# A change to a kernel

A Trainium2 kernel in Tile. Each change is traced through the code before it is run; then its result is given, and at the end why.

## The inputs

From the reference program:

~~~python
D_MODEL = 1024
BATCH = 1
SEQ = 256
DEPTH = 2
N_MIXERS = 2
N_HEADS = 8
HEAD_DIM = D_MODEL // N_HEADS
ATTN_WIDTH = N_HEADS * HEAD_DIM
BLOCK = 256
TOPK_BLOCKS = 3
QUERY_CHUNK = 32
CONV_WIDTH = 3
D_FF = int(math.ceil((8 * D_MODEL / 3) / 256) * 256)
N_ATTN_LAYERS = (DEPTH + 1) // 2
N_CONV_LAYERS = DEPTH // 2
EPS = 1e-6
kernel_name = "hybrid_moba_shortconv_adaln"
_drawn_inputs = setup_inputs
def setup_inputs(seed: int = 0) -> dict:
    key = jax.random.key(seed)
    ks = jax.random.split(key, 16)
    f32 = jnp.float32
    nrm = lambda k, shape, s: (jax.random.normal(k, shape, f32) * s)
    return {
        "x": nrm(ks[0], (BATCH, SEQ, D_MODEL), 1.0),
        "c": nrm(ks[1], (BATCH, D_MODEL), 1.0),
        "w_ada": nrm(ks[2], (DEPTH, D_MODEL, 6 * D_MODEL), 0.5 * D_MODEL ** -0.5),
        "b_ada": nrm(ks[3], (DEPTH, 6 * D_MODEL), 0.02),
        "norm_mix": 1.0 + nrm(ks[4], (DEPTH, D_MODEL), 0.02),
        "norm_ffn": 1.0 + nrm(ks[5], (DEPTH, D_MODEL), 0.02),
        "w_qkv": nrm(ks[6], (N_ATTN_LAYERS, D_MODEL, 3 * ATTN_WIDTH), D_MODEL ** -0.5),
        "w_o": nrm(ks[7], (N_ATTN_LAYERS, ATTN_WIDTH, D_MODEL), ATTN_WIDTH ** -0.5),
        "q_gain": 1.0 + nrm(ks[8], (N_ATTN_LAYERS, HEAD_DIM), 0.02),
        "k_gain": 1.0 + nrm(ks[9], (N_ATTN_LAYERS, HEAD_DIM), 0.02),
        "w_in": nrm(ks[10], (N_CONV_LAYERS, D_MODEL, 3 * D_MODEL), D_MODEL ** -0.5),
        "conv_w": nrm(ks[11], (N_CONV_LAYERS, CONV_WIDTH, D_MODEL), CONV_WIDTH ** -0.5),
        "w_out": nrm(ks[12], (N_CONV_LAYERS, D_MODEL, D_MODEL), D_MODEL ** -0.5),
        "w_gate_up": nrm(ks[13], (DEPTH, D_MODEL, 2 * D_FF), D_MODEL ** -0.5),
        "w_down": nrm(ks[14], (DEPTH, D_FF, D_MODEL), D_FF ** -0.5),
    }
def setup_inputs(seed=0):
    import zlib
    import numpy as np
    out = dict(_drawn_inputs(seed))
    spreads = {}
    factors = {'norm_mix': 4.619, 'norm_ffn': 6.491, 'q_gain': 8.0, 'k_gain': 8.0}
    for name, (base, spread) in spreads.items():
        noise = np.random.default_rng([zlib.crc32(name.encode()), seed]).standard_normal(out[name].shape)
        drawn = base * np.exp(spread * noise) if base else spread * noise
        out[name] = __import__('jax').numpy.asarray(drawn.astype(out[name].dtype))
    for name, factor in factors.items():
        out[name] = (out[name] * factor).astype(out[name].dtype)
    return out
~~~

## The kernel

This version passes the check below.

~~~python
from contextlib import ExitStack, nullcontext
import concourse.bass as bass
import concourse.tile as tile
from concourse import mybir
from concourse._compat import with_exitstack
from concourse.masks import make_identity
F32 = mybir.dt.float32
F32R = mybir.dt.float32r
BF16 = mybir.dt.bfloat16
AF = mybir.ActivationFunctionType
ALU = mybir.AluOpType
AX = mybir.AxisListType
P = 128
S = 256
D = 1024
KD = D // P
H = 8
HD = 128
DEPTH = 2
D_FF = 2816
KF = D_FF // P
CW = 256
EPS = 1e-6
MASKED = -1e30
SH_M, SC_M, G_M, SH_F, SC_F, G_F = range(6)
N_COLS = DEPTH * 48 + 58 + KD
@with_exitstack
def trunk_kernel(ctx: ExitStack, tc: tile.TileContext, out_in, x_t, cols_in, scale_in, shift_in, ada_in, qk_rows, kv_in,
                 o_in, in_in, gu_in, down_in, out_f):
    nc = tc.nc
    const = ctx.enter_context(tc.tile_pool(name="const", bufs=1))
    wpool = ctx.enter_context(tc.tile_pool(name="wpool", bufs=1))
    act = ctx.enter_context(tc.tile_pool(name="act", bufs=1))
    tmp = ctx.enter_context(tc.tile_pool(name="tmp", bufs=2))
    psum = ctx.enter_context(tc.tile_pool(name="psum", bufs=1, space=bass.MemoryType.PSUM))
    def ps_gemm(name):
        return psum.tile([P, 2, CW], F32, tag="gemm", name=name, bufs=4)
    def ps_misc(name):
        return psum.tile([P, 512], F32, tag="misc", name=name, bufs=2)
    def ps_alt2(name):
        return psum.tile([P, 2, CW], F32, tag="alt", name=name, bufs=2)
    def ps_alt(name):
        return psum.tile([P, 512], F32, tag="alt", name=name, bufs=2)
    cols = const.tile([P, N_COLS], F32, name="cols")
    nc.sync.dma_start(cols, cols_in)
    b_cols, v_cols, c_cols = cols[:, :DEPTH * 48], cols[:, DEPTH * 48:N_COLS - KD], cols[:, N_COLS - KD:]
    ident = const.tile([P, P], F32, name="ident")
    make_identity(nc, ident)
    one = const.tile([P, 1], F32, name="one")
    nc.vector.memset(one, 1.0)
    firsts = const.tile([P, 1], F32, name="firsts")
    nc.vector.memset(firsts, 0.0)
    for g in range(4):
        nc.vector.memset(firsts[32 * g:32 * g + 1], 1.0)
    inv_d = const.tile([P, 1], F32, name="inv_d")
    nc.vector.memset(inv_d, 1.0 / D)
    eps = const.tile([P, 1], F32, name="eps")
    nc.vector.memset(eps, EPS)
    causal = const.tile([P, P], F32, name="causal")
    nc.gpsimd.memset(causal, 0.0)
    nc.gpsimd.affine_select(out=causal, in_=causal, pattern=[[-1, P]], compare_op=ALU.is_ge, fill=MASKED, base=0,
                            channel_multiplier=1)
    mask_r = const.tile([P, P], F32R, name="mask_r")
    ident_r = const.tile([P, P], F32R, name="ident_r")
    sc = const.tile([P, KD], F32, name="sc")
    def load(src, n, name):
        wf = wpool.tile([P, 8, CW], F32, tag="wf", name=name, bufs=5)
        flat = wf.rearrange("p k c -> p (k c)")[:, :n]
        nc.sync.dma_start(flat, src)
        return flat
    lows, later = [], []
    def behind_of(ins):
        return tc.issue_after(ins) if ins is not None else nullcontext()
    def prep(src, nk, name, early=False, whole=False, hold=None):
        wf = load(src, nk * CW, "wf_" + name).rearrange("p (k c) -> p k c", c=CW)
        wh = wpool.tile([P, 8, CW], F32R, tag="wh", name="wh_" + name, bufs=3)
        wl = wpool.tile([P, 8, CW], F32R, tag="wl", name="wl_" + name, bufs=3)
        half = nk // 2
        for a, b in ((0, nk),) if whole else ((0, half), (half, nk)):
            def part(a=a, b=b):
                with tc.high_priority(400 if early and a == 0 else 0):
                    nc.scalar.activation(wh[:, a:b], wf[:, a:b], AF.Copy)
                    lows[:] = [nc.vector.tensor_sub(wl[:, a:b], wf[:, a:b], wh[:, a:b].bitcast(F32)).ins]
            if hold is None or a == 0:
                part()
            else:
                hold.append(part)
        return wh, wl
    mod = const.tile([P, DEPTH * 48], F32, name="mod")
    c_all = const.tile([P, D], F32, name="c_all")
    def ada_sum(dst, w, name):
        t = tmp.tile([P, D], F32, tag="prod", name="prod_" + name, bufs=1)
        nc.vector.scalar_tensor_tensor(t, w, 1.0, c_all, op0=ALU.mult, op1=ALU.mult, accum_out=dst)
    homes, behind, scaled = {}, [], []
    def landing(tag, n):
        t = both(tag, f"land_{tag}{n}")
        return [t[:, i, :2 * D] for i in range(2)]
    def at_home(pieces, tag):
        rooms = []
        for n, (_, *key) in enumerate(pieces):
            homes[tuple(key)] = (rooms, n, tag)
    def ada_piece(l, part, i):
        name = f"wa_{l}_{part}_{i}"
        if (l, part, i) in homes:
            rooms, n, tag = homes[l, part, i]
            if not rooms:
                rooms.extend(landing(tag, f"{l}{part}"))
            w = rooms[n % 2]
            nc.sync.dma_start(w, ada_in[l, part, i])
        else:
            w = load(ada_in[l, part, i], 2 * D, name)
        w = w.rearrange("p (n d) -> p n d", d=D)
        if (l, part, i) in homes:
            behind.append((l, part, i, w))
        else:
            last_shift = (l, part, i) == (0, SH_F, 3)
            with behind_of(lows[0] if (l, part) == (0, SH_F) else None), tc.high_priority(400 if last_shift else 0):
                ada_sums(l, part, i, w)
            ada_all_rows()
    SHARED = ((0, G_F), (1, SH_M), (1, SC_M), (1, G_M), (1, SC_F), (1, SH_F))
    def ada_sums(l, part, i, w):
        if (l, part) in SHARED:
            nc.vector.tensor_tensor(w, w, c_all.unsqueeze(1).to_broadcast([P, 2, D]), op=ALU.mult)
            scaled.append((l, part, i, w))
            return
        for n in range(2):
            ada_sum(mcol(l, part, 2 * i + n), w[:, n], f"{l}_{part}_{i}_{n}")
        ada_ends(l, part, i)
    def ada_rows(l, part, i, w):
        for n in range(2):
            nc.scalar.activation(w[:, n], w[:, n], AF.Copy, accum_out=mcol(l, part, 2 * i + n))
        ada_ends(l, part, i)
    def ada_all_rows():
        for args in scaled:
            ada_rows(*args)
        scaled.clear()
    def ada_ends(l, part, i):
        if i == 3:
            m = mod[:, l * 48 + part * KD:][:, :KD]
            nc.vector.tensor_add(m, m, b_cols[:, l * 48 + part * KD:][:, :KD])
            if part in (SC_M, SC_F):
                g = v_cols[:, (0 if part == SC_M else 16) + l * KD:][:, :KD]
                nc.vector.scalar_tensor_tensor(m, m, 1.0, g, op0=ALU.add, op1=ALU.mult)
    def mcol(l, part, k):
        i = l * 48 + part * KD + k
        return mod[:, i:i + 1]
    def ada_first(m):
        return tuple(wpool.tile([P, 8, CW], F32, tag="wf", name=f"wa0_{t}{m}", bufs=5)
                     .rearrange("p k c -> p (k c)").rearrange("p (n d) -> p n d", n=2) for t in ("sh", "sc"))
    def load_first(tiles, src, k):
        nc.sync.dma_start(tiles[:, k % 2], src[k])
    def first_rows(k, between=()):
        wf = wpool.tile([P, 8, CW], F32, tag="wf", name=f"wf_qk_{k}", bufs=5)
        flat = wf.rearrange("p k c -> p (k c)")
        n = D if k else D // 2
        nc.sync.dma_start(flat[:, :n], qk_rows[k][:, :n])
        for args in between:
            load_first(*args)
        nc.sync.dma_start(flat[:, n:D + D // 2], qk_rows[k][:, n:])
        return wf
    RAW = KD * (S + 2)
    def both(tag, name, dtype=F32):
        return act.tile([P, 2, {"a": KF * S + 16, "z": RAW, "h": KD * S}[tag]], dtype, tag=tag, name=name)
    def rows_of(t, nk):
        return t[:, :, :nk * S].rearrange("p c (k s) -> p c k s", s=S)
    def parts_of(t):
        return t[:, 0], t[:, 1]
    both("a", "first_a")
    xT = act.tile([P, KD, S], F32, name="xT")
    hs = parts_of(rows_of(both("h", "m0", F32R), KD))
    first_z = both("z", "first_z")
    x_tok = first_z[:, 0, :2 * D].rearrange("p (t d) -> p t d", d=D)
    for t in range(2):
        nc.sync.dma_start(x_tok[:, t], x_t[:, t])
    shifts, scales = ada_first(0)
    load_first(scales, scale_in, 0)
    load_first(shifts, shift_in, 0)
    wf = first_rows(0)
    qg = const.tile([P, 1], F32, name="qg")
    kg = v_cols[:, 57:58]
    def conv_col(j, k):
        return v_cols[:, 32 + j * KD + k:][:, :1]
    chunks = []
    def add(key, src, nk=KD):
        chunks.append(("w", key, src, nk))
    def ada(l, part):
        return [("a", l, part, i) for i in range(4)]
    def mix(adas, ws, skip=0):
        done = 0
        for i, w in enumerate(ws):
            chunks.append(w)
            want = (len(adas) * max(i + 1 - skip, 0)) // (len(ws) - skip)
            chunks.extend(adas[done:want])
            done = want
    def w(key, src, nk=KD):
        return ("w", key, src, nk)
    qkv = []
    for n, t in ((1, "k"), (2, "v")):
        for j in range(2 if t == "k" else 0, 4):
            qkv.append(w((t, j), kv_in[n * 4 + j - 6]))
    qkv += [w(("o", j), o_in[j]) for j in range(4)]
    adas = ada(0, G_M) + ada(0, SC_F) + ada(0, SH_F)
    for i, ch in enumerate(qkv):
        chunks.append(ch)
        chunks.extend(a for a, at in zip(adas, (2, 2, 2, 2, 4, 4, 4, 4, 7, 7, 8, 9)) if at == i)
    def ffn_chunks(l):
        gu, dn = [], []
        for j in range(KF // 2):
            gu.append(w(("g", l, j), gu_in[l, j]))
            gu.append(w(("u", l, j), gu_in[l, KF // 2 + j]))
        for j in range(4):
            for i, (a, n) in enumerate(((0, 8), (8, 8), (16, 6))):
                dn.append(w(("d", l, j, i), down_in[l, j][:, a * CW:(a + n) * CW], n))
        return gu, dn
    gu, dn = ffn_chunks(0)
    adas = ada(0, G_F) + ada(1, SH_M) + ada(1, SC_M)
    mix(adas, gu, 4)
    at_home(adas, "z")
    adas = ada(1, G_M) + ada(1, SC_F)
    mix(adas, dn)
    at_home(adas[2:], "h")
    cin = []
    for j in range(4):
        for n, t in ((1, "cg"), (2, "cu"), (0, "cb")):
            cin.append(w((t, j), in_in[n * 4 + j]))
    late = dict(zip((6, 8, 10, 12), ada(1, SH_F)))
    for i, ch in enumerate(cin + [w(("co", j), out_in[j]) for j in range(4)]):
        chunks.append(ch)
        if i in late:
            chunks.append(late[i])
    at_home(ada(1, SH_F), "a")
    gu, dn = ffn_chunks(1)
    mix(ada(1, G_F), gu, 4)
    at_home(ada(1, G_F), "z")
    mix([], dn)
    ready = {}
    pos = [0]
    order = [i for i, ch in enumerate(chunks) if ch[0] == "w"]
    place = {chunks[i][1]: n for n, i in enumerate(order)}
    AHEAD = 2
    first_two = [(t, l, 0) for t in "gu" for l in range(2)] + [("cg", 0), ("cu", 0)]
    def produce(upto, hold=None, put_off=False):
        while pos[0] < len(chunks) and pos[0] <= upto:
            ch = chunks[pos[0]]
            if ch[0] == "a":
                ada_piece(*ch[1:])
            else:
                due, behind[:] = list(behind), []
                ready[ch[1]] = prep(ch[2], ch[3], "_".join(map(str, ch[1])), ch[1] in first_two,
                                    in_one(*ch[1]), hold)
                def sums(due=due):
                    for args in due:
                        with behind_of(lows[0] if args[:3] == (0, G_F, 0) else None):
                            ada_sums(*args)
                    ada_all_rows()
                if hold is None and not put_off:
                    sums()
                else:
                    later.append(sums)
            pos[0] += 1
    def in_one(t, *at):
        return {"o": True, "g": 3 <= at[-1] < 10, "u": 3 <= at[-1] < 10, "d": len(at) > 1 and at[1] < 3,
                "cg": at[-1] >= 2, "cu": at[-1] >= 2, "cb": at[-1] >= 1}.get(t, False)
    def get(key, ahead=AHEAD):
        n = place[key]
        produce(order[min(n + ahead, len(order) - 1)])
        return ready.pop(key)
    def halves(t):
        return t.rearrange("p (a b) -> p a b" if len(t.shape) == 2 else "p o (a b) -> p o a b", a=2)
    def in_order(ps):
        return ps.rearrange("p (b a) -> p a b" if len(ps.shape) == 2 else "p o (b a) -> p o a b", a=2)
    def mm3(ps, lhs, rhs, first, last):
        (ah, al), (bh, bl) = lhs, (t.rearrange("p (a b) -> p b a", a=2) for t in rhs)
        ps = ps.rearrange("p (b a) -> p b a", a=2)
        nc.tensor.matmul(ps, ah, bh, start=first, stop=False, skip_group_check=True)
        nc.tensor.matmul(ps, ah, bl, start=False, stop=False, skip_group_check=True)
        nc.tensor.matmul(ps, al, bh, start=False, stop=last, skip_group_check=True)
    def feat_gemm(parts, xs, nk):
        xh, xl = xs
        for k in range(nk):
            for ps, (wh, wl) in parts:
                for o in range(2):
                    cs = slice(o * P, (o + 1) * P)
                    mm3(ps[:, o], (wh[:, k, cs], wl[:, k, cs]), (xh[:, k], xl[:, k]),
                        k == 0 and o == 0, k == nk - 1)
    def tok_gemm(parts, xs, nk, between={}):
        xh, xl = xs
        for k in range(nk):
            for fn, *args in between.get(k, ()):
                fn(*args)
            for ps, (wh, wl) in parts:
                for t in range(2):
                    ts = slice(t * P, (t + 1) * P)
                    mm3(ps[:, t], (xh[:, k, ts], xl[:, k, ts]), (wh[:, k], wl[:, k]),
                        k == 0 and t == 0, k == nk - 1)
    def raw_in(t, end):
        return tuple(f[:, end - RAW:end].rearrange("p (k s) -> p k s", s=S + 2) for f in parts_of(t))
    def rstd_rows(r, name):
        ps = ps_misc(name)
        for t in range(2):
            nc.tensor.transpose(ps[:, t * P:(t + 1) * P], r[:, t:t + 1].to_broadcast([P, P]), ident)
        return ps[:, :S]
    def modulated_tile(hs, l, sh, scl, rows, k, name):
        t = tmp.tile([P, S], F32, tag="t", name="t_" + name, bufs=3)
        nc.vector.scalar_tensor_tensor(t, xT[:, k], mcol(l, scl, k), rows, op0=ALU.mult, op1=ALU.mult)
        nc.scalar.activation(hs[0][:, k], t, AF.Identity, bias=mcol(l, sh, k))
        return nc.vector.scalar_tensor_tensor(hs[1][:, k], t, mcol(l, sh, k), hs[0][:, k].bitcast(F32),
                                              op0=ALU.add, op1=ALU.subtract).ins
    def modulated(l, sh, scl, rows, name):
        hs = rows_of(both("h", name, F32R), KD)
        for k in range(KD):
            last = modulated_tile(parts_of(hs), l, sh, scl, rows, k, f"{name}_{k}")
        return hs, last
    class Norm:
        def __init__(self, name, l, sh, scl, raw):
            self.name, self.n, self.l, self.sh, self.scl, self.raw = name, 0, l, sh, scl, raw
        def square(self, k):
            if k % 2:
                return
            sq = tmp.tile([P, 2, S], F32, tag="sq", name=f"sq_{self.name}_{k}", bufs=2)
            nc.scalar.activation(sq, xT[:, k:k + 2], AF.Square)
            if self.n == 0:
                self.sum = sq
            elif self.n == 1:
                s = tmp.tile([P, 2, S], F32, tag="tap", name=f"ss_{self.name}_{k}", bufs=1)
                nc.vector.tensor_add(s, self.sum, sq)
                self.sum = s
            else:
                nc.vector.tensor_add(self.sum, self.sum, sq)
            self.n += 1
            if self.n == KD // 2:
                nc.vector.tensor_add(self.sum[:, 0], self.sum[:, 0], self.sum[:, 1])
                self.sum = self.sum[:, 0]
        def operand(self, k):
            self.raw = self.raw() if callable(self.raw) else self.raw
            rh, rl = (t.rearrange("p k (a b) -> p k a b", a=2) for t in self.raw)
            a = mcol(self.l, self.scl, k)
            nc.scalar.activation(rh[:, k, :, :P], halves(xT[:, k]), AF.Copy, scale=a)
            self.last = nc.vector.scalar_tensor_tensor(rl[:, k, :, :P], halves(xT[:, k]), a, rh[:, k, :, :P].bitcast(F32),
                                                       op0=ALU.mult, op1=ALU.subtract).ins
            if k == (4 if self.sh == SH_F else 0):
                i = self.l * 48 + self.sh * KD
                sh = mod[:, i:i + KD].unsqueeze(2).to_broadcast([P, KD, 2])
                nc.scalar.activation(rh[:, :, :, P], sh, AF.Copy)
                nc.vector.tensor_sub(rl[:, :, :, P], sh, rh[:, :, :, P].bitcast(F32))
        def rstd(self):
            ps = ps_misc("ms_" + self.name)
            for t in range(2):
                ts = slice(t * P, (t + 1) * P)
                nc.tensor.matmul(ps[:, t:t + 1], self.sum[:, ts], inv_d, start=True, stop=True)
            sd = tmp.tile([P, 2], F32, tag="sd", name="sd_" + self.name)
            r = tmp.tile([P, 2], F32, tag="rs", name="rs_" + self.name)
            with tc.high_priority(400):
                nc.scalar.activation(sd, ps[:, :2], AF.Sqrt, bias=eps)
                last = nc.vector.reciprocal(r, sd).ins
            self.r = r
            return last
        def rows(self):
            rows = tmp.tile([P, S], F32, tag="rrow", name="rrow_" + self.name, bufs=1)
            rr = rstd_rows(self.r, "rr_" + self.name)
            with tc.high_priority(400):
                nc.scalar.activation(rows, rr, AF.Copy)
            return rows
    def mm2(ps, lhs, x, first, last):
        ah, al = lhs
        x = x.rearrange("p c (a b) -> p c b a", a=2)
        ps = ps.rearrange("p (c b a) -> p c b a", c=2, a=2)
        nc.tensor.matmul(ps, ah, x, start=first, stop=False, skip_group_check=True)
        nc.tensor.matmul(ps[:, 0], al, x[:, 0], start=False, stop=last, skip_group_check=True)
    def feat_gemm2(pss, w, x, nk):
        wh, wl = w
        for k in range(nk):
            for o in range(2):
                cs = slice(o * P, (o + 1) * P)
                mm2(pss[o], (wh[:, k, cs], wl[:, k, cs]), x[:, :, k], k == 0, k == nk - 1)
    def summed(pss, dst, name):
        for o in range(2):
            low = tmp.tile([P, S], F32, tag="t", name=f"low_{name}_{o}", bufs=3)
            nc.scalar.activation(halves(low), in_order(pss[o][:, S:]), AF.Copy)
            nc.vector.tensor_add(halves(dst[:, o]), in_order(pss[o][:, :S]), halves(low))
    def residual(ps, l, gate, k):
        x = halves(xT[:, k])
        for i in reversed(range(ps.shape[1] // S)):
            nc.vector.scalar_tensor_tensor(x, in_order(ps[:, i * S:(i + 1) * S]), mcol(l, gate, k), x, op0=ALU.mult,
                                           op1=ALU.add)
    def out_proj(keys, xs, l, gate, done, between={}, wide=False, first_two=False):
        groups = [[0, 1], [2], [3]] if first_two else [[j] for j in range(4)]
        for js in groups:
            tag, n = ("alt", 2) if first_two and js == [2] else ("gemm", 4)
            pss = {(j, o): psum.tile([P, 2 * S if wide else S], F32, tag=tag, name=f"op_{keys[j][0][0][0]}_{l}_{j}_{o}", bufs=n)
                   for j in js for o in range(2)}
            base = 0
            total = sum(nk for _, nk in keys[0])
            for i, (_, nk) in enumerate(keys[0]):
                ws = {j: get(keys[j][i][0]) for j in js}
                tiles = [(j, o, k) for j in js for o in range(2) for k in range(nk)]
                if js[0] == 0:
                    tiles.sort(key=lambda t: t[2])
                last = None
                for j, o, k in tiles:
                    if js[0] == 0 and k != last:
                        last = k
                        for fn, *args in between.get(k, ()):
                            fn(*args)
                    wh, wl = ws[j]
                    cs = slice(o * P, (o + 1) * P)
                    ws_k, first, last_k = (wh[:, k, cs], wl[:, k, cs]), base + k == 0, base + k == total - 1
                    if wide and not (base + k >= total - 2 and (j, o) == (3, 1)):
                        mm2(pss[j, o], ws_k, xs[:, :, base + k], first, last_k)
                    else:
                        mm3(pss[j, o][:, :S], ws_k, (xs[:, 0, base + k], xs[:, 1, base + k]), first, last_k)
                base += nk
            with tc.high_priority(400):
                ks = [[2 * j, 2 * j + 1] for j in js]
                pss = {2 * j + o: ps for (j, o), ps in pss.items()}
                for group in ks:
                    for k in group:
                        residual(pss[k], l, gate, k)
                    for fn in done:
                        for k in group:
                            fn(k)
    def split(dst, k, src, name, psum_src=False):
        nc.scalar.activation(dst[0][:, k], src, AF.Copy)
        nc.vector.tensor_sub(dst[1][:, k], src, dst[0][:, k].bitcast(F32))
    def raw_gemm(keys, norm, name):
        raw = norm.raw
        pss = [[psum.tile([P, S + 2], F32, tag=tag, name=f"raw_{name}_{i}{o}", bufs=n) for o in range(2)]
               for i, (tag, n) in enumerate((("gemm", 4), ("alt", 2)))]
        ws = [get(k, 0) for k in keys]
        held = []
        with behind_of(norm.last):
            produce(order[place[keys[-1]] + 1], held)
        for k in range(KD):
            if k == 3:
                with behind_of(lows[0]):
                    last = norm.rstd()
                with behind_of(last):
                    for fn in held:
                        fn()
                    produce(order[place[keys[-1]] + AHEAD], put_off=True)
            if k == 4:
                rows = norm.rows()
                with tc.high_priority(400):
                    hs, last = modulated(norm.l, norm.sh, norm.scl, rows, name)
                with behind_of(last):
                    for fn in later:
                        fn()
                    later.clear()
            for ps, (wh, wl) in zip(pss, ws):
                for o in range(2):
                    cs = slice(o * P, (o + 1) * P)
                    mm3(ps[o], (wh[:, k, cs], wl[:, k, cs]), (raw[0][:, k], raw[1][:, k]), k == 0, k == KD - 1)
        res = []
        for i, tag in enumerate("sa"):
            y = tmp.tile([P, 2, S], F32, tag=tag, name=f"rawy_{name}_{i}")
            b = tmp.tile([P, 2], F32, tag="rawb", name=f"rawb_{name}_{i}")
            for o in range(2):
                nc.vector.tensor_copy(b[:, o:o + 1], pss[i][o][:, S:S + 1])
                nc.vector.tensor_mul(halves(y[:, o]), in_order(pss[i][o][:, :S]), halves(rows))
            res.append((y, b))
        return res[0], res[1], hs
    def ffn(l, norm, av, done):
        for j in range(KF // 2):
            if j == 0:
                (s, bs), (a, ba), hs = raw_gemm([("g", l, j), ("u", l, j)], norm, f"f{l}")
                for o in range(2):
                    nc.scalar.activation(s[:, o], s[:, o], AF.Silu, bias=bs[:, o:o + 1])
                    nc.vector.scalar_tensor_tensor(a[:, o], a[:, o], ba[:, o:o + 1], s[:, o], op0=ALU.add,
                                                   op1=ALU.mult)
            else:
                s = tmp.tile([P, 2, S], F32, tag="s", name=f"s_{l}_{j}")
                a = tmp.tile([P, 2, S], F32, tag="a", name=f"a_{l}_{j}")
                if l == 1 or True:
                    pg = [psum.tile([P, 2 * S], F32, tag="gemm", name=f"pg_{l}_{j}_{o}", bufs=4) for o in range(2)]
                    feat_gemm2(pg, get(("g", l, j)), hs, KD)
                    summed(pg, s, f"g{l}{j}")
                    nc.scalar.activation(s, s, AF.Silu)
                else:
                    pg = ps_gemm(f"pg_{l}_{j}")
                    feat_gemm([(pg, get(("g", l, j)))], parts_of(hs), KD)
                    nc.scalar.activation(halves(s), in_order(pg), AF.Silu)
                if l == 1 or j > 3:
                    pu = [(ps_misc if j % 2 else ps_alt)(f"pu_{l}_{j}_{o}") for o in range(2)]
                    feat_gemm2(pu, get(("u", l, j)), hs, KD)
                    summed(pu, a, f"u{l}{j}")
                    nc.vector.tensor_mul(a, a, s)
                else:
                    pu = (ps_misc if j % 2 else ps_alt)(f"pu_{l}_{j}").rearrange("p (o s) -> p o s", s=S)
                    feat_gemm([(pu, get(("u", l, j)))], parts_of(hs), KD)
                    nc.vector.tensor_mul(halves(a), halves(s), in_order(pu))
            split(parts_of(av), slice(2 * j, 2 * j + 2), a, f"{l}_{j}")
        out_proj([[(("d", l, j, i), n) for i, n in enumerate((8, 8, 6))] for j in range(4)], av, l, G_F, done, wide=True)
    def mod_sums(w, name, room=ps_misc):
        n = w.shape[1]
        ps = room("mod_ps_" + name)[:, :n * P]
        for k in range(KD):
            g = 32 * (k % 4)
            nc.tensor.matmul(ps[g:g + 32].rearrange("p (n c) -> p n c", c=P), sc[:, k:k + 1].to_broadcast([P, 32]),
                             w[:, :, k * P:(k + 1) * P], start=k < 4, stop=k >= 4, skip_group_check=True,
                             tile_position=(0, g))
        y = tmp.tile([P, 2 * P], F32, tag="t", name="mod_y_" + name, bufs=3)[:, :n * P]
        nc.scalar.activation(y, ps, AF.Copy)
        return y
    def mod_columns(y, name):
        ps = ps_misc(f"mod_c_{name}")
        n = y.shape[1] // P
        for i in range(n):
            nc.tensor.matmul(ps[:, i:i + 1], y[:, i * P:(i + 1) * P], firsts, start=True, stop=True)
        return ps[:, :n]
    def shift_columns(y, k):
        ps = mod_columns(y, f"sh{k}")
        for n in range(ps.shape[1]):
            nc.scalar.activation(mcol(0, SH_M, k + n), ps[:, n:n + 1], AF.Identity,
                                 bias=b_cols[:, SH_M * KD + k + n:][:, :1])
    def scale_of(m, k, sums):
        nc.vector.scalar_tensor_tensor(m, sums, b_one[:, k:k + 1], v_cols[:, k:k + 1], op0=ALU.add, op1=ALU.mult)
    def scale_column(w, k):
        m = mcol(0, SC_M, k)
        ada_sum(m, w, f"sc{k}")
        scale_of(m, k, m)
    def normed(k):
        t = tmp.tile([P, S], F32, tag="t", name=f"t_m0_{k}", bufs=3)
        nc.vector.scalar_tensor_tensor(t, xT[:, k], mcol(0, SC_M, k), rows0, op0=ALU.mult, op1=ALU.mult)
        return t
    def w_high(wf, ops, a):
        nc.scalar.activation(ops[0][:, a:a + 2], wf[:, a:a + 2], AF.Copy)
    def w_low(wf, ops, a):
        wh, wl = ops
        nc.vector.tensor_sub(wl[:, a:a + 2], wf[:, a:a + 2], wh[:, a:a + 2].bitcast(F32))
    def w_operands(k, wf):
        ops = (wpool.tile([P, 8, CW], F32R, tag="wh", name=f"wh_qk_{k}", bufs=3),
               wpool.tile([P, 8, CW], F32R, tag="wl", name=f"wl_qk_{k}", bufs=3))
        w_high(wf, ops, 0)
        return ops
    def operands(k, t, wf, ops):
        nc.scalar.activation(hs[0][:, k], t, AF.Identity, bias=mcol(0, SH_M, k))
        w_low(wf, ops, 0)
        nc.vector.scalar_tensor_tensor(hs[1][:, k], t, mcol(0, SH_M, k), hs[0][:, k].bitcast(F32),
                                       op0=ALU.add, op1=ALU.subtract)
        for a in (2, 4):
            w_high(wf, ops, a)
            w_low(wf, ops, a)
    def first_products(k, ops, js):
        units = [(j, t) for j in js for t in range(2)]
        for g in [units[i:i + 4] for i in range(0, len(units), 4)]:
            for wi, hi in ((0, 0), (1, 0), (0, 1)):
                for j, t in g:
                    ts = slice(t * P, (t + 1) * P)
                    w, h = ops[wi], hs[hi]
                    lhs, rhs = (w[:, j, ts], h[:, k]) if j < 4 else (h[:, k, ts], w[:, j])
                    nc.tensor.matmul(accs[j][:, t].rearrange("p (b a) -> p b a", a=2), lhs,
                                     rhs.rearrange("p (a b) -> p b a", a=2), start=k == 0 and t == 0 and not wi and not hi,
                                     stop=k == KD - 1 and hi == 1, skip_group_check=True)
    def early_room(name):
        return psum.tile([P, 512], F32, tag="gemm", name=name, bufs=4)
    def keep_warm(n):
        ps = ps_misc("warm")
        for _ in range(n):
            nc.tensor.matmul(ps[:, :2 * P].rearrange("p (n c) -> p n c", c=P), ident_r,
                             ident_r.unsqueeze(1).to_broadcast([P, 2, P]), start=True, stop=True, skip_group_check=True)
    def turn_x(i, room):
        ps = room(f"xT_{i}").rearrange("p (k s) -> p k s", s=S)
        for k in range(2):
            for t in range(2):
                nc.tensor.transpose(ps[:, k, t * P:(t + 1) * P], x_tok[:, t, (2 * i + k) * P:][:, :P], ident)
        return ps
    with tc.manual_schedule(engines={mybir.EngineType.PE, mybir.EngineType.DVE, mybir.EngineType.Activation}):
        nc.vector.tensor_copy(ident_r, ident)
        nc.vector.tensor_copy(mask_r, causal)
        std = const.tile([P, 2], F32, name="std0")
        nc.scalar.activation(std[:, :1], eps, AF.Silu)
        keep_warm(4)
        nc.scalar.activation(sc, c_cols, AF.Silu)
        nc.scalar.activation(std[:, :1], eps, AF.Sqrt)
        b_one = const.tile([P, KD], F32, name="b_one")
        nc.vector.tensor_scalar(b_one, b_cols[:, SC_M * KD:][:, :KD], 1.0, None, op0=ALU.add)
        nc.vector.tensor_scalar(qg, v_cols[:, 56:57], HD ** -0.5, None, op0=ALU.mult)
        c_ps = [ps_alt(f"c_ps_{i}") for i in range(2)]
        for k in range(KD):
            nc.tensor.matmul(c_ps[k // 4][:, k % 4 * P:][:, :P], sc[:, k:k + 1].to_broadcast([P, P]), ident, start=True,
                             stop=True)
        keep_warm(6)
        sq = first_z[:, 1]
        ssq = const.tile([P, 2], F32, name="ssq0")
        nc.scalar.activation(sq[:, :D], x_tok[:, 0], AF.Square, accum_out=ssq[:, 0:1])
        nc.vector.scalar_tensor_tensor(sq[:, D:2 * D], x_tok[:, 1], 1.0, x_tok[:, 1], op0=ALU.mult, op1=ALU.mult,
                                       accum_out=ssq[:, 1:2])
        for i in range(2):
            nc.scalar.activation(c_all[:, i * 512:(i + 1) * 512], c_ps[i], AF.Copy)
        nc.scalar.activation(std, ssq, AF.Sqrt, bias=eps, scale=1.0 / D)
        rstd0 = const.tile([P, 2], F32, name="rstd0")
        nc.vector.reciprocal(rstd0, std)
        x_ps = turn_x(0, ps_alt)
        nc.vector.tensor_copy(xT[:, 0:2], x_ps)
        y = mod_sums(scales[:, 0:1], "sc0")
        rr0 = rstd_rows(rstd0, "rr_0")
        rows0 = tmp.tile([P, S], F32, tag="rrow", name="rows0", bufs=1)
        nc.scalar.activation(rows0, rr0, AF.Copy)
        ps = mod_columns(y, "sc0")
        scale_of(mcol(0, SC_M, 0), 0, ps)
        y = mod_sums(shifts[:, 0:1], "sh0", early_room)
        x_ps = turn_x(1, ps_alt)
        t = normed(0)
        nc.vector.tensor_copy(xT[:, 2:4], x_ps)
        ops = w_operands(0, wf)
        shift_columns(y, 0)
        x_ps = [turn_x(i, ps_alt) for i in (2, 3)]
        operands(0, t, wf, ops)
        for i in range(2):
            nc.scalar.activation(xT[:, 4 + 2 * i:6 + 2 * i], x_ps[i], AF.Copy)
        accs = [ps_gemm(f"pq_{j}") for j in range(4)] + [ps_alt2(f"pk_{j}") for j in range(2)]
        for k in range(KD):
            n = k + 1
            if n < KD:
                early = []
                if n % 2 == 0:
                    shifts, scales = ada_first(n // 2)
                    load_first(shifts, shift_in, n)
                    load_first(shifts, shift_in, n + 1)
                    early = [(scales, scale_in, n + 1)]
                elif n == 1:
                    load_first(shifts, shift_in, 1)
                    load_first(scales, scale_in, 1)
                if n % 2 == 0:
                    load_first(scales, scale_in, n)
                wf = first_rows(n, early)
            ja, jb = ((2, 4), (3, 5), (2, 4), (0, 2))[min(k, 3)]
            sums = n < KD and (n == 1 or n % 2 == 0)
            first_products(k, ops, range(0, ja))
            if sums:
                y = mod_sums(shifts[:, 1:2] if n == 1 else shifts, f"sh{n}")
            if n < KD:
                scale_column(scales[:, n % 2], n)
            first_products(k, ops, range(ja, jb))
            if n < KD:
                ops_n = w_operands(n, wf)
                if sums:
                    shift_columns(y, n)
                t = normed(n)
            first_products(k, ops, range(jb, 6))
            if n < KD:
                operands(n, t, wf, ops_n)
                ops = ops_n
    qkvp = both("a", "qkvp")
    qT = qkvp[:, 0, :2 * H * S].rearrange("p (a h s) -> p a h s", a=2, h=H)
    vp = qkvp[:, 1, :2 * D + H * 3 * P]
    v_sb = vp[:, :2 * D].rearrange("p (t d) -> p t d", d=D)
    probs = vp[:, 2 * D:].rearrange("p (h s) -> p h s", s=3 * P)
    rq = const.tile([P, 2, 2, 4], F32, name="rq")
    def tok_rstd(dst, src, name):
        ss = tmp.tile([P, 4], F32, tag="ss", name="ss_" + name)
        for t in range(2):
            for h in range(2):
                sq = tmp.tile([P, HD], F32, tag="sqh", name=f"sqh_{name}_{t}{h}")
                nc.scalar.activation(sq, src[:, t, h * HD:(h + 1) * HD], AF.Square,
                                     accum_out=ss[:, 2 * t + h:2 * t + h + 1])
        sd = tmp.tile([P, 4], F32, tag="sd4", name="sd_" + name)
        nc.scalar.activation(sd, ss, AF.Sqrt, bias=eps, scale=1.0 / HD)
        nc.vector.reciprocal(dst, sd)
    turned, prob = {}, {}
    q_sq = {}
    def q_features(j, src):
        q_sq[j] = tmp.tile([P, 2, CW], F32, tag="s", name=f"qsq_{j}")
        nc.scalar.activation(halves(q_sq[j]), in_order(src), AF.Square)
        nc.vector.tensor_scalar(halves(qT[:, 0, 2 * j:2 * j + 2]), in_order(src), qg, None, op0=ALU.mult)
    def q_sums(ps, a):
        for g in range(4):
            nc.tensor.matmul(ps[32 * g:32 * g + 32, a], one.to_broadcast([P, 32]), q_sq[2 * a + g // 2][:, g % 2],
                             start=True, stop=True, skip_group_check=True, tile_position=(0, 32 * g))
    def q_rstd(src):
        y = tmp.tile([P, 2, S], F32, tag="s", name="q_y")
        nc.scalar.activation(y, src, AF.Copy)
        ps = ps_misc("q_cols")
        for a in range(2):
            for t in range(2):
                nc.tensor.transpose(ps[:, (2 * a + t) * P:][:, :P], y[:, a, t * P:(t + 1) * P], ident)
        sd = tmp.tile([P, 2, 2, 4], F32, tag="sdq", name="sd_q", bufs=1)
        nc.scalar.activation(sd, ps.rearrange("p (a t g r) -> p a t g r", a=2, t=2, r=32)[:, :, :, :, 0], AF.Sqrt,
                             bias=eps, scale=1.0 / HD)
        nc.vector.reciprocal(rq, sd)
    def to_features(j, src):
        tk = tmp.tile([P, 2, CW], F32, tag="s", name=f"tk_{j}")
        rk = tmp.tile([P, 4], F32, tag="rk", name=f"rk_{j}")
        tok_rstd(rk, src, f"{j}")
        for t in range(2):
            for h in range(2):
                cs = slice(h * HD, (h + 1) * HD)
                nc.scalar.activation(tk[:, t, cs], src[:, t, cs], AF.Copy, scale=rk[:, 2 * t + h:2 * t + h + 1])
        turned[j] = tk
    def turn(j):
        tk = turned.pop(j)
        pt = ps_misc(f"pt_{j}")
        for h in range(2):
            for t in range(2):
                nc.tensor.transpose(pt[:, h * S + t * P:][:, :P], tk[:, t, h * HD:(h + 1) * HD], ident)
        nc.scalar.activation(qT[:, 1, 2 * j:2 * j + 2], pt.rearrange("p (h s) -> p h s", s=S), AF.Copy, scale=kg)
    def softmax(h):
        q, k = qT[:, 0, h], qT[:, 1, h]
        ps = ps_alt(f"s_{h}")
        nc.tensor.matmul(ps[:, 0:P], q[:, 0:P], k[:, 0:P], start=True, stop=False, skip_group_check=True)
        nc.tensor.matmul(ps[:, P:3 * P], q[:, P:S], k, start=False, stop=False, skip_group_check=True)
        nc.tensor.matmul(ps.rearrange("p (t q) -> p t q", t=2)[:, :, :P], ident_r,
                         mask_r.unsqueeze(1).to_broadcast([P, 2, P]), start=False, stop=True, skip_group_check=True)
        mx = tmp.tile([P, 2], F32, tag="mx", name=f"mx_{h}")
        nb = tmp.tile([P, 2], F32, tag="nb", name=f"nb_{h}")
        sums = tmp.tile([P, 2], F32, tag="sums", name=f"sums_{h}")
        rs = tmp.tile([P, 2], F32, tag="rsm", name=f"rsm_{h}")
        pr = tmp.tile([P, 3 * P], F32, tag="a", name=f"pr_{h}")
        spans = (slice(0, P), slice(P, 3 * P))
        for t, sp in enumerate(spans):
            nc.vector.reduce_max(mx[:, t:t + 1], ps[:, sp], axis=AX.X)
        r = rq[:, h // 4, :, h % 4]
        nc.vector.scalar_tensor_tensor(nb, mx, -1.0, r, op0=ALU.mult, op1=ALU.mult)
        for t, sp in enumerate(spans):
            nc.scalar.activation(pr[:, sp], ps[:, sp], AF.Exp, bias=nb[:, t:t + 1], scale=r[:, t:t + 1],
                                 accum_out=sums[:, t:t + 1])
        nc.vector.reciprocal(rs, sums)
        for t, sp in enumerate(spans):
            nc.scalar.activation(pr[:, sp], pr[:, sp], AF.Copy, scale=rs[:, t:t + 1])
        prob[h] = pr
    def turn_probs(h):
        pr = prob.pop(h)
        pt = ps_misc(f"prt_{h}")
        for i in range(3):
            nc.tensor.transpose(pt[:, i * P:(i + 1) * P], pr[:, i * P:(i + 1) * P], ident)
        nc.scalar.activation(probs[:, h], pt[:, :3 * P], AF.Copy)
    ov = rows_of(both("z", "ov", F32R), KD)
    def mix_values(h):
        po = ps_misc(f"po_{h}")
        cs = slice(h * HD, (h + 1) * HD)
        nc.tensor.matmul(po[:, :S], v_sb[:, 0, cs], probs[:, h, :S], start=True, stop=False)
        nc.tensor.matmul(po[:, P:S], v_sb[:, 1, cs], probs[:, h, S:], start=False, stop=True)
        split(parts_of(ov), h, po[:, :S], f"o{h}")
    ahead = get(("k", 2))
    for j in range(3):
        q_features(j, accs[j])
    q_ps = ps_misc("q_sums").rearrange("p (a s) -> p a s", s=S)
    q_sums(q_ps, 0)
    q_features(3, accs[3])
    q_sums(q_ps, 1)
    q_rstd(q_ps)
    for j in range(2):
        to_features(j, accs[4 + j])
    plan = {}
    points = [[2, 3], [2, 7], [3, 3], [3, 7], [4, 3], [4, 7], [5, 3], [5, 6], [6, 0], [6, 3], [6, 5]]
    plan[0, 4] = [(turn, 0)]
    for i, at in enumerate(points):
        plan[tuple(at)] = [(fn, n) for fn, n, ok in ((mix_values, i - 3, 0 <= i - 3), (turn_probs, i - 2, 0 <= i - 2 < 8),
                                                     (turn, i + 1, i < 3), (softmax, i, i < 8)) if ok]
    def between(g):
        return {k: plan[g, k] for k in range(KD) if (g, k) in plan}
    for j in range(2, 4):
        pk = ps_gemm(f"pk_{j}")
        tok_gemm([(pk, ahead if j == 2 else get(("k", j)))], hs, KD, between(j - 2))
        to_features(j, pk)
    for j in range(4):
        pv = ps_gemm(f"pv_{j}")
        tok_gemm([(pv, get(("v", j)))], hs, KD, between(2 + j))
        nc.scalar.activation(v_sb[:, :, j * CW:(j + 1) * CW], pv, AF.Copy)
    av = both("a", "a0", F32R)
    n0 = Norm("n0", 0, SH_F, SC_F, raw_in(av, KF * S))
    av = rows_of(av, KF)
    out_proj([[(("o", j), KD)] for j in range(4)], ov, 0, G_M, (n0.square, n0.operand), between(6),
             first_two=True)
    zv = []
    def zv_room():
        t = both("z", "zv", F32R)
        zv.append(rows_of(t, KD))
        return raw_in(t, RAW)
    n1 = Norm("n1", 1, SH_M, SC_M, zv_room)
    ffn(0, n0, av, (n1.square, n1.operand))
    ups = [act.tile([P, 2, S + 2], F32, tag=f"up{i}", name=f"up{i}") for i in range(2)]
    for u in ups:
        nc.vector.memset(u[:, :, 0:2], 0.0)
    for j in range(4):
        up = ups[j % 2]
        if j == 0:
            (cg, bc), (cu, bu), hs = raw_gemm([("cg", j), ("cu", j)], n1, "m1")
            for o in range(2):
                nc.scalar.activation(cg[:, o], cg[:, o], AF.Identity, bias=bc[:, o:o + 1])
                nc.vector.scalar_tensor_tensor(up[:, o, 2:], cu[:, o], bu[:, o:o + 1], cg[:, o], op0=ALU.add,
                                               op1=ALU.mult)
        else:
            pc = [psum.tile([P, 2 * S], F32, tag="gemm", name=f"pc_{j}_{o}", bufs=4) for o in range(2)]
            feat_gemm2(pc, get(("cg", j)), hs, KD)
            cg = tmp.tile([P, 2, S], F32, tag="s", name=f"cg_{j}")
            summed(pc, cg, f"cg{j}")
            pu = ps_gemm(f"pu_{j}")
            feat_gemm([(pu, get(("cu", j)))], parts_of(hs), KD)
            with tc.high_priority(400):
                nc.vector.tensor_mul(halves(up[:, :, 2:]), halves(cg), in_order(pu))
        pb = (ps_alt2 if j else ps_gemm)(f"pb_{j}")
        feat_gemm([(pb, get(("cb", j)))], parts_of(hs), KD)
        y = tmp.tile([P, 2, S], F32, tag="a", name=f"y_{j}")
        with tc.high_priority(400):
            for o in range(2):
                k = 2 * j + o
                nc.scalar.activation(y[:, o], up[:, o, 0:S], AF.Copy, scale=conv_col(0, k))
            y1 = tmp.tile([P, 2, S], F32, tag="tap", name=f"tap_{j}", bufs=1)
            for o in range(2):
                nc.scalar.activation(y1[:, o], up[:, o, 1:1 + S], AF.Copy, scale=conv_col(1, 2 * j + o))
            for o in range(2):
                nc.scalar.activation(up[:, o, 2:], up[:, o, 2:], AF.Copy, scale=conv_col(2, 2 * j + o))
            nc.vector.tensor_add(y, y, y1)
            nc.vector.tensor_add(y, y, up[:, :, 2:])
        z = tmp.tile([P, 2, S], F32, tag="s", name=f"z_{j}")
        with tc.high_priority(400):
            nc.vector.tensor_mul(halves(z), halves(y), in_order(pb))
            split(parts_of(zv[0]), slice(2 * j, 2 * j + 2), z, f"z{j}")
    av = both("a", "a1", F32R)
    n2 = Norm("n2", 1, SH_F, SC_F, raw_in(av, KF * S))
    av = rows_of(av, KF)
    out_proj([[(("co", j), KD)] for j in range(4)], zv[0], 1, G_M, (n2.square, n2.operand), wide=True)
    def store(k):
        if k >= KD - 2:
            nc.sync.dma_start(out_f[:, k], xT[:, k])
        elif k % 2:
            nc.sync.dma_start(out_f[:, k - 1:k + 1], xT[:, k - 1:k + 1])
    ffn(1, n2, av, (store,))
def _lay_out(inputs):
    import numpy as np
    a = {k: np.asarray(v) for k, v in inputs.items()}
    def feats(v):
        return v.reshape(-1, P).T
    def chunks(w):
        k, j = w.shape[0] // P, w.shape[1] // CW
        return w.reshape(k, P, j, CW).transpose(2, 1, 0, 3).reshape(j, P, k * CW)
    ada = a["w_ada"].reshape(DEPTH, D, 6, KD, P)
    turned = ada.transpose(0, 2, 3, 4, 1)
    qkv = a["w_qkv"][0]
    halved = qkv.reshape(D, -1, CW // 2, 2).transpose(0, 1, 3, 2).reshape(D, -1)
    qkv = np.concatenate([qkv[:, :D], halved[:, D:]], axis=1)
    def sums(part):
        return ada[0, :, part].reshape(KD, P, KD, P).transpose(2, 1, 0, 3).reshape(KD, P, D)
    return {
        "out": chunks(a["w_out"][0]),
        "x_tok": a["x"][0].reshape(2, P, D).transpose(1, 0, 2),
        "cols": np.concatenate([feats(a[n]) for n in ("b_ada", "norm_mix", "norm_ffn", "conv_w", "q_gain", "k_gain", "c")],
                               axis=1),
        "scale": np.concatenate([sums(SC_M)[:1], turned[0, SC_M, 1:]]),
        "shift": sums(SH_M),
        "ada": turned.reshape(DEPTH, 6, 4, 2, P, D).transpose(0, 1, 2, 4, 3, 5).reshape(DEPTH, 6, 4, P, 2 * D),
        "qk_rows": qkv[:, :D + D // 2].reshape(KD, P, D + D // 2),
        "kv": chunks(qkv[:, D + D // 2:]),
        "o": chunks(a["w_o"][0]),
        "in": chunks(a["w_in"][0]),
        "gate_up": np.stack([chunks(w) for w in a["w_gate_up"]]),
        "down": np.stack([chunks(w) for w in a["w_down"]]),
    }
def kernel(**inputs):
    import numpy as _np
    import concourse.bacc as _bacc
    import concourse.tile as _tile
    from concourse import mybir as _mybir
    from concourse.bass_utils import run_bass_kernel_spmd as _run
    nc = _bacc.Bacc("TRN2", target_bir_lowering=False, num_devices=1)
    arrays, args = {}, []
    for name, a in _lay_out(inputs).items():
        a = _np.ascontiguousarray(a)
        arrays[f"in_{name}_dram"] = a
        args.append(nc.dram_tensor(f"in_{name}_dram", a.shape, _mybir.dt.from_np(a.dtype), kind="ExternalInput").ap())
    args.append(nc.dram_tensor("out_0_dram", (P, KD, S), _mybir.dt.from_np(_np.dtype("float32")),
                               kind="ExternalOutput").ap())
    with _tile.TileContext(nc) as tc:
        trunk_kernel(tc, *args)
    r = _run(nc, [arrays], core_ids=[0])
    return _np.ascontiguousarray(r.results[0]["out_0_dram"].transpose(2, 1, 0).reshape(1, S, D))
~~~

## The check

Each version is built for the chip and then run in the instruction-level simulator with its race detector on. The run must end, and the outputs must be finite and agree with the reference within bounds. A version can fail by a data race, a semaphore race, a deadlock, NaN or inf, wrong values, a read of memory that it has not written, or a refusal by the build. The simulator fills memory that was never written with NaN and refuses most reads of bytes that still belong to an earlier tile. Tile gives a tile its slot at its first write; tiles of one tag take their slots in the order in which the code first writes them, while other ready work may be reordered; a deadlock over slots is found when the kernel is built. The race detector takes semaphore waits and drains, with what follows from them, as order. Queue order serves between TensorE's matmuls and transposes, except in the row-tile case below; on another engine it does not order a compute instruction's write after an earlier compute instruction's read, whatever the distance. It also counts as data races, when nothing orders them, two engines on one PSUM bank and 32-partition quadrant, reads included; two matmuls from different row tiles of one tiling mode into one bank and quadrant; and two Pool instructions in which different Q7 cores both read or both write the same 16 partitions, the cores being counted from each operand's start partition. A wait on an engine's compute instruction covers its earlier compute instructions. Most reads of SBUF or PSUM bytes last written under another tensor's name are refused, padding included.

## Change 1, to the kernel above

~~~diff
--- before.py
+++ after.py
@@ -338,7 +338,7 @@
             nc.scalar.activation(rh[:, k, :, :P], halves(xT[:, k]), AF.Copy, scale=a)
             self.last = nc.vector.scalar_tensor_tensor(rl[:, k, :, :P], halves(xT[:, k]), a, rh[:, k, :, :P].bitcast(F32),
                                                        op0=ALU.mult, op1=ALU.subtract).ins
-            if k == (4 if self.sh == SH_F else 0):
+            if k == (0 if self.sh != SH_F else 4 if self.l else 3):
                 i = self.l * 48 + self.sh * KD
                 sh = mod[:, i:i + KD].unsqueeze(2).to_broadcast([P, KD, 2])
                 nc.scalar.activation(rh[:, :, :, P], sh, AF.Copy)
@@ -747,6 +747,7 @@
     for i, at in enumerate(points):
         plan[tuple(at)] = [(fn, n) for fn, n, ok in ((mix_values, i - 3, 0 <= i - 3), (turn_probs, i - 2, 0 <= i - 2 < 8),
                                                      (turn, i + 1, i < 3), (softmax, i, i < 8)) if ok]
+    plan[6, 5].append((produce, order[place["o", 3]] + 1))
     def between(g):
         return {k: plan[g, k] for k in range(KD) if (g, k) in plan}
     for j in range(2, 4):
~~~

### Trace

1. Hunks in order.
   - Hunk 1: in `Norm.operand`, the tile index at which the eight shift columns are copied into column P of `rh`/`rl` becomes 3 for `n0` (l=0, SH_F), stays 4 for `n2`, and stays 0 for `n1`. It touches `mod`, and the raw part of tile `a0` (tag "a").
   - Hunk 2: appends `(produce, order[place["o", 3]] + 1)` to `plan[6, 5]`. It touches tags "wf" and "prod", `pos`, `lows` and `mod`.

2. Index of the new call. The weights in `qkv` are k2, k3, v0..v3, o0..o3, at i = 0..9. The positions `(2,2,2,2,4,4,4,4,7,7,8,9)` put SH_F pieces 0 and 1 after o1, piece 2 after o2 and piece 3 after o3. So `order[place["o", 3]] + 1` is exactly `("a", 0, SH_F, 3)`; the next chunk is g(0,0), which the call leaves alone.

3. Does `plan[6, 5]` exist, and is it run? The last point is i=10. It passes `0 <= i - 3` for `mix_values` 7; `turn_probs` 8, `turn` and `softmax` fail their conditions. The value is a one-element list, so append works. `out_proj` gets `between(6)` and unpacks `fn, *args`, giving `produce(X)` once, at k=5 of group [0,1]. Both names are bound before the plan is built.

4. What is `pos` at that point? Group [0,1] first calls `get(o,0)`, which reaches o2, then `get(o,1)`, which reaches o3. So `pos` is `order[o3]+1` and the loop runs once, through `ada_piece(0, SH_F, 3)`. Later `get(o,2)` finds `pos` at g(0,0) and produces that alone. No chunk is skipped or doubled, and the order of wf tiles stays F0, F1, o2, F2, o3, F3, g.

5. Are all columns written before the new read? `operand(3)` reads `mod[:, 24:32]`. It is traced after group [0,1]'s matmuls, in the `done` loop over k 0..3. Pieces 0, 1 and 2 came with `get(o,1)`; piece 3 now comes at k=5, with `ada_ends` adding `b_cols` at i==3. Without the second hunk, columns 30 and 31 would have been read before their write, since `get(o,2)` follows those `done` calls. With it, the RAW edges run from the writes to both the ACT copy and the DVE subtract.

6. Could this make a cycle? `(0, SH_F)` sums are issued behind `lows[0]`, which is o3's low subtract. Operand tags have three slots, so o3 takes o0's slot, released by the last o0 matmul of group [0,1]. The chain is: matmuls 0/1 → o3 high/low → F3 sums → shift copy at k=3. Do those matmuls need anything in the chain? They read `ov`, whose head 7 comes from `mix_values(7)`, listed before `produce` in the same point. That split needs PE, ACT, DVE and `v_sb`, `probs`, but neither `mod` nor o3. The residuals wait only on PE and G_M columns. No edge returns.

7. Slots for the moved load. F3's wf likely takes the slot of the fifth tile before it, F0, released by F0's sums, which stand behind o1's low. That one needs no matmul of this group: o0, o1 and o2 take the slots of v1, v2 and v3. Tag "prod" has one slot and F0..F3 pass through it in unchanged order. The two F3 products finish before any later user writes.

8. Does the DVE edge trap a needed instruction? `issue_after` gives edges only to instructions traced in its block, the F3 sums and bias add. The head 7 subtract is outside it and can go before the blocked low subtract. The high priority changes choice among ready work, not readiness.

9. Overlap in `a0`. A raw row has 258 elements, split as 2×129: `operand` writes 0..127 of each half, the shift copy writes element 128. Copying at 3 rather than 4 puts it ahead of operands 4..7, whose bytes are disjoint. The tile's first write remains `operand(0)`, so taking tag "a" after `qkvp` is unchanged. `raw_gemm` is traced after all eight operands and reads the completed columns.

10. Scheduler state. `scaled` is empty when `ada_all_rows` runs, since (0, SH_F) is not in `SHARED`; `behind` and `later` are untouched. The l=1 norm keeps index 4, and `n1` still takes 0. Operand shapes, engines and PSUM tiles are all as before.

11. Weighing. The riskiest new access is the read of `mod[:, 24:32]` in `operand(3)`; the appended `produce` at `plan[6, 5]` places piece 3's write ahead of it. The dependence through o3's slot only delays the copy. The forecast is a pass.

Verdict before the run: it passes the check (chance of passing: 91 in 100).

### Result

The version passed the check. It also gave the right result on a Trainium2 chip.

## Why change 1 passed

A near version read memory that it had not written, or went out of bounds:

~~~text
RuntimeError: Attempt to read data for sbuf tensor mod_97 (id: 16) accessed memory that's partially uninitialized
~~~

From that version to this one:

~~~diff
--- before.py
+++ after.py
@@ -748,4 +748,5 @@
         plan[tuple(at)] = [(fn, n) for fn, n, ok in ((mix_values, i - 3, 0 <= i - 3), (turn_probs, i - 2, 0 <= i - 2 < 8),
                                                      (turn, i + 1, i < 3), (softmax, i, i < 8)) if ok]
+    plan[6, 5].append((produce, order[place["o", 3]] + 1))
     def between(g):
         return {k: plan[g, k] for k in range(KD) if (g, k) in plan}
~~~

`operand(3)` of `n0` now copies the shift columns `mod[:, 24:32]`. It is traced in the `done` loop right after the matmuls of group [0,1]. Columns 30 and 31 come from the last piece, `("a", 0, SH_F, 3)`, which lies after o3 in `chunks`. `get(("o", 1))` stops at o3, and the next call, `get(("o", 2))`, comes only after those `done` calls.

The line that keeps it right is `plan[6, 5].append((produce, order[place["o", 3]] + 1))`. It runs at k=5 inside group [0,1], so both `ada_sum` writes and the bias add of `ada_ends` are traced before the read. Tile then orders the read after them.

The near version differs by that line alone. Its message says that a read of `mod_97` was "partially uninitialized". This fits six of the eight columns written and two not; the message names no instruction, so the ACT copy in `operand(3)` is the likely reader.

The early piece makes no cycle. Its sums stand behind o3's low subtract, which waits for o0's operand slot. The group's matmuls free that slot without reading `mod` or o3. The rule, that a read must follow the write in traced order, fits the message.

The trace in hindsight. The forecast was right. Step 5 decided it: it placed piece 3's write ahead of `operand(3)` and predicted that columns 30 and 31 would be unwritten without the second hunk. The near run supports that.

Step 5 has one false statement: "Pieces 0, 1 and 2 came with `get(o,1)`". Pieces 0 and 1 lie between o1 and o2, so `get(("o", 0))`, which reaches o2, produces them; only piece 2 comes with `get(("o", 1))`. The conclusion stands.

The pass settles the doubts about a slot cycle in steps 6 to 8. No step rested on left-out lines.

To carry over. When a read of columns filled piece by piece is moved to an earlier loop index, find which prefetch call traces the last piece and check that it comes before the moved read. If that piece's production is moved too, follow its issue edge through the operand slots for a cycle.
